# A change to a kernel

A Trainium2 kernel in Tile for eight cores. Each change is traced through the code before it is run; then its result is given, and at the end why.

## The inputs

From the reference program:

~~~python
D_MODEL = 1024
BATCH = 1
SEQ = 2048
DEPTH = 2
CTX_LEN = 256
GRID_W = 64
Q_BLOCK = 128
ROPE_THETA = 10000.0
EPS = 1e-6
MLA_HEADS = 6
MLA_Q_RANK = 256
MLA_KV_RANK = 128
MLA_NOPE = 64
MLA_ROPE = 32
MLA_V = 64
MLA_WIDTH = MLA_HEADS * MLA_V
GQA_HEADS = 6
GQA_KV_HEADS = 2
GQA_HEAD_DIM = 64
GQA_WIDTH = GQA_HEADS * GQA_HEAD_DIM
CONV_CH = 256
CONV_K = 31
MIX_WIDTH = MLA_WIDTH + GQA_WIDTH + CONV_CH
L_MLA_KV = 0
L_MLA_KR = L_MLA_KV + MLA_KV_RANK
L_GQA_K = L_MLA_KR + MLA_ROPE
L_GQA_V = L_GQA_K + GQA_KV_HEADS * GQA_HEAD_DIM
KV_COLS = L_GQA_V + GQA_KV_HEADS * GQA_HEAD_DIM
OFF_MLA_Q = 0
OFF_KV = OFF_MLA_Q + MLA_Q_RANK
OFF_GQA_Q = OFF_KV + KV_COLS
OFF_CONV = OFF_GQA_Q + GQA_WIDTH
OFF_GATE = OFF_CONV + 2 * CONV_CH
IN_COLS = OFF_GATE + MIX_WIDTH
kernel_name = "hybrid_mla_gqa_conformer_dit"
_drawn_inputs = setup_float32
def setup_float32(seed: int = 0) -> dict:
    key = jax.random.key(0)
    ks = jax.random.split(key, 24)
    f32 = jnp.float32
    nrm = lambda k, shape, s: jax.random.normal(k, shape, f32) * s
    L, D = DEPTH, D_MODEL
    return {
        'x': nrm(ks[0], (BATCH, SEQ, D), 1.0),
        'c': nrm(ks[1], (BATCH, D), 1.0),
        'ctx': nrm(ks[2], (BATCH, CTX_LEN, D), 1.0),
        'c_ctx': nrm(ks[3], (D,), 1.0),
        'norm_w': 1.0 + nrm(ks[4], (L, D), 0.05),
        'w_mod': nrm(ks[5], (L, D, 3 * D), 0.5 * D ** -0.5),
        'b_mod': nrm(ks[6], (L, 3 * D), 0.02),
        'w_in': nrm(ks[7], (L, D, IN_COLS), D ** -0.5),
        'mla_q_norm': 1.0 + nrm(ks[8], (L, MLA_Q_RANK), 0.05),
        'mla_w_uq': nrm(ks[9], (L, MLA_Q_RANK, MLA_HEADS * (MLA_NOPE + MLA_ROPE)), MLA_Q_RANK ** -0.5),
        'mla_kv_norm': 1.0 + nrm(ks[10], (L, MLA_KV_RANK), 0.05),
        'mla_w_ukv': nrm(ks[11], (L, MLA_KV_RANK, MLA_HEADS * (MLA_NOPE + MLA_V)), MLA_KV_RANK ** -0.5),
        'gqa_q_norm': 1.0 + nrm(ks[12], (L, GQA_HEAD_DIM), 0.05),
        'gqa_k_norm': 1.0 + nrm(ks[13], (L, GQA_HEAD_DIM), 0.05),
        'conv_dw_w': nrm(ks[14], (L, CONV_K, CONV_CH), CONV_K ** -0.5),
        'conv_dw_b': nrm(ks[15], (L, CONV_CH), 0.02),
        'conv_ln_w': 1.0 + nrm(ks[16], (L, CONV_CH), 0.05),
        'conv_ln_b': nrm(ks[17], (L, CONV_CH), 0.02),
        'conv_pw_w': nrm(ks[18], (L, CONV_CH, CONV_CH), CONV_CH ** -0.5),
        'conv_pw_b': nrm(ks[19], (L, CONV_CH), 0.02),
        'w_out': nrm(ks[20], (L, MIX_WIDTH, D), MIX_WIDTH ** -0.5),
        'final_norm_w': 1.0 + nrm(ks[21], (D,), 0.05),
    }
def setup_float32(seed=0):
    import zlib
    import numpy as np
    out = dict(_drawn_inputs(seed))
    spreads = {}
    factors = {'ctx': 8.0,
     'c_ctx': 7.48,
     'norm_w': 8.0,
     'b_mod': 6.087,
     'mla_q_norm': 8.0,
     'mla_w_uq': 4.122,
     'mla_kv_norm': 8.0,
     'gqa_q_norm': 8.0,
     'gqa_k_norm': 8.0,
     'conv_dw_b': 8.0,
     'conv_ln_w': 8.0,
     'conv_ln_b': 8.0,
     'conv_pw_b': 8.0}
    for name, (base, spread) in spreads.items():
        noise = np.random.default_rng([zlib.crc32(name.encode()), seed]).standard_normal(out[name].shape)
        drawn = base * np.exp(spread * noise) if base else spread * noise
        out[name] = __import__('jax').numpy.asarray(drawn.astype(out[name].dtype))
    for name, factor in factors.items():
        out[name] = (out[name] * factor).astype(out[name].dtype)
    return out
def setup_inputs():
    return {k: jnp.asarray(v).astype(jnp.bfloat16) for k, v in setup_float32(0).items()}
~~~

## The kernel

This version passes the check below. Parts that the changes do not touch are left out, as marked.

~~~python
import numpy as np
import concourse.bass as bass
from concourse import mybir
from concourse.masks import make_identity
F32, F16, BF16 = mybir.dt.float32, mybir.dt.float16, mybir.dt.bfloat16
AF, ALU, AX = mybir.ActivationFunctionType, mybir.AluOpType, mybir.AxisListType
ALL = ("core_a", "core_b", "hbm")
GROUPS = [list(range(8))]
EPS = 1e-6
KONE = 64.0
def input_shard_spec():
    return {
        "x": (None, ALL, None),
        "ctx": (None, ALL, None),
        "w_mod": (None, None, ALL),
    }
def _rope_tables():
    tab = np.zeros((8, 3, 128, 192), np.float32)
    def cs(dim, row, col):
        half = dim // 4
        fr = 10000.0 ** (-np.arange(half, dtype=np.float64) / half)
        ar, ac = row[:, None] * fr[None], col[:, None] * fr[None]
        c = np.concatenate([np.cos(ar), np.cos(ar), np.cos(ac), np.cos(ac)], 1)
        s = np.concatenate([-np.sin(ar), np.sin(ar), -np.sin(ac), np.sin(ac)], 1)
        return c, s
    for r in range(8):
        for t in range(2):
            pos = r * 256 + t * 128 + np.arange(128)
            c, s = cs(32, pos // 64, pos % 64)
            tab[r, t, :, 0:32], tab[r, t, :, 32:64] = c, s
            c, s = cs(64, pos // 64, pos % 64)
            tab[r, t, :, 64:128], tab[r, t, :, 128:192] = c, s
        tab[r, 2, :, 0:32] = 1.0
        tab[r, 2, :, 64:128] = 1.0
    return tab.reshape(24, 128, 192)
TILES = [(0, 128), (128, 128), (256, 32)]
def kernel(tc, ins, outs):
    nc = tc.nc
    out = outs[0]
    V, S, P, T, SY = nc.vector, nc.scalar, nc.gpsimd, nc.tensor, nc.sync
# ... lines 41 to 43 left out
    with es:
        cst = es.enter_context(tc.sbuf_pool(name="cst", bufs=1))
        wp = es.enter_context(tc.sbuf_pool(name="wp", bufs=1))
        st = es.enter_context(tc.sbuf_pool(name="st", bufs=2))
        kp = es.enter_context(tc.sbuf_pool(name="kp", bufs=1))
        dr = es.enter_context(tc.tile_pool(name="dr", bufs=1, space=bass.MemoryType.DRAM))
        pp = es.enter_context(tc.psum_pool(name="pp", bufs=2))
        cnt = [0]
        def ps_mm(dtype=F32, free=512):
            cnt[0] += 1
            return pp.tile([128, free], dtype, name=f"mm{cnt[0]}", tag="mm", bufs=3)
        def ps_st():
            cnt[0] += 1
            return pp.tile([128, 512], F32, name=f"st{cnt[0]}", tag="st", bufs=3)
        def ps_o(dtype=F32, free=512):
            cnt[0] += 1
            return pp.tile([128, free], dtype, name=f"po{cnt[0]}", tag="po", bufs=2)
        SLOT = {}
        for nm in ("xhat", "xb0", "xb1", "xb2", "gb0", "gb1", "ob"):
            SLOT[nm] = ("big4", 4096, 3)
        for nm in ("kv", "sq", "qb", "sqq", "q32", "ropeA", "ropeB", "gq", "gk", "h32", "otmp", "cx", "c32", "z", "junk", "ccv"):
            SLOT[nm] = ("mid", 2560, 8)
        for nm in ("th", "zz", "scp"):
            SLOT[nm] = ("sm", 1280, 5)
        for nm in ("h0", "h1", "KS0", "KS1", "pt"):
            SLOT[nm] = ("A", 4608, 5)
        def stage():
            t = stile([128, 2048], F16, "stg")
            return [t[:, q * 768:(q + 1) * 768].rearrange("p (h d) -> p h d", h=6) for q in range(2)]
        SLOT["stg"] = SLOT["diag"] = ("big4", 4096, 3)
        SLOT["fw"] = ("big4", 4096, 3)
        def stile(shape, dtype, tag, bufs=None):
            cnt[0] += 1
            if tag in SLOT:
                slot, size, bufs = SLOT[tag]
                es_ = mybir.dt.size(dtype)
                free = int(np.prod(shape[1:]))
                t = st.tile([128, size // es_], dtype, name=f"{tag}{cnt[0]}", tag=slot, bufs=bufs)
                v = t[0:shape[0], 0:free]
                if len(shape) == 3:
                    v = v.rearrange("p (a b) -> p a b", b=shape[2])
                return v
            return st.tile(shape, dtype, name=f"{tag}{cnt[0]}", tag=tag, bufs=bufs)
        id32 = cst.tile([128, 128], F32, name="id32")
        id16 = cst.tile([128, 128], F16, name="id16")
        idb = cst.tile([128, 128], BF16, name="idb")
        make_identity(nc, id32[:])
        V.tensor_copy(id16[:], id32[:])
        V.tensor_copy(idb[:], id32[:])
        mhalf = cst.tile([128, 16], F32, name="mhalf")
        V.memset(mhalf[:], -0.5)
        vec = cst.tile([102, 128], BF16, name="vec")
        row = {}
        at = 0
        for nm, n in (("c", 8), ("c_ctx", 8), ("norm_w", 16), ("b_mod", 48), ("mla_q_norm", 4),
                      ("mla_kv_norm", 2), ("conv_dw_b", 4), ("conv_ln_w", 4), ("conv_ln_b", 4), ("conv_pw_b", 4)):
            ap = ins[nm]
            flat = ap[:] if len(ap.shape) == 1 else ap[:, :].flatten()
            S.dma_start(out=vec[at:at + n, :], in_=flat.rearrange("(r p) -> r p", p=128))
            row[nm] = at
            at += n
        dww = cst.tile([124, 128], BF16, name="dww")
        S.dma_start(out=dww[:], in_=ins["conv_dw_w"][:, :, :].flatten().rearrange("(r p) -> r p", p=128))
        wmt = wp.tile([128, 8, 1024], BF16, name="wmt", tag="w_out", bufs=1)
        wm = [wmt[:].rearrange("p a b -> p (a b)")[:, l * 3072:(l + 1) * 3072].rearrange("p (k n) -> p k n", k=8) for l in range(2)]
        for l in range(2):
            SY.dma_start(out=wm[l], in_=ins["w_mod"][l, :, :].rearrange("(k p) n -> p k n", p=128))
        x = [cst.tile([n, 1024], F32, name=f"x{i}") for i, (o, n) in enumerate(TILES)]
        xb = [stile([n, 1024], BF16, f"xb{i}", bufs=1) for i, (o, n) in enumerate(TILES)]
        SY.dma_start(out=xb[0][:], in_=ins["x"][0, 0:128, :])
        SY.dma_start(out=xb[1][:], in_=ins["x"][0, 128:256, :])
        SY.dma_start(out=xb[2][:], in_=ins["ctx"][0, :, :])
        WG = ((256, 672), (1056, 1184, 1312, 1440), (1184, 1312, 1440, 1568), (0, 256), (672, 1056),
              (1568, 1952), (1952, 2336), (2336, 2592))
        def load_weights(l):
            src = ins["w_in"][l, :, :].rearrange("(k p) n -> p k n", p=128)
            wmap = {}
            def load_in(gs):
                for gi in gs:
                    g = WG[gi]
                    w = wp.tile([128, 8, 416], BF16, name=f"w{l}_{gi}", tag="w_in", bufs=3)
                    at_ = 0
                    for a, b in zip(g[::2], g[1::2]):
                        SY.dma_start(out=w[:, :, at_:at_ + b - a], in_=src[:, :, a:b])
                        wmap[a, b] = (w, at_ - a)
                        at_ += b - a
            def get(k, a, b):
                for (x0, x1), (w, sh) in wmap.items():
                    if x0 <= a and b <= x1:
                        return w[:, k, a + sh:b + sh]
                assert 0, (a, b)
            load_in((0, 1, 2))
            uq = wp.tile([128, 2, 576], BF16, name=f"uq{l}", tag="uq", bufs=1)
            SY.dma_start(out=uq[:], in_=ins["mla_w_uq"][l, :, :].rearrange("(k p) n -> p k n", p=128))
            ukv = wp.tile([128, 768], BF16, name=f"ukv{l}", tag="ukv", bufs=1)
            SY.dma_start(out=ukv[:], in_=ins["mla_w_ukv"][l, :, :])
            load_in((3, 4, 5, 6, 7))
            pw = wp.tile([128, 2, 256], BF16, name=f"pw{l}", tag="pw", bufs=2)
            SY.dma_start(out=pw[:], in_=ins["conv_pw_w"][l, :, :].rearrange("(k p) n -> p k n", p=128))
            return get, uq, ukv, pw
        def load_wout(l):
            wo = wp.tile([128, 8, 1024], BF16, name=f"wo{l}", tag="w_out", bufs=1)
            SY.dma_start(out=wo[:], in_=ins["w_out"][l, :, :].rearrange("(k p) n -> p k n", p=128))
            return wo
        wts = load_weights(0)
        rope = cst.tile([128, 3, 192], F32, name="rope")
        rtab = nc.inline_tensor(_rope_tables(), name="rope_tab")
        P.dma_start(out=rope[:], in_=rtab[bass.ds(pid * 3, 3), :, :].rearrange("t p f -> p t f"))
        gqw = cst.tile([128, 2, 2, 64], BF16, name="gqw")
        for j, nm in enumerate(("gqa_q_norm", "gqa_k_norm")):
            P.dma_start(out=gqw[:, j, :, :], in_=ins[nm][:, :].partition_broadcast(128))
        for i, (o, n) in enumerate(TILES):
            V.tensor_copy(x[i][:], xb[i][:])
        VT = cst.tile([128, 102], F32, name="VT")
        pv = ps_mm(BF16, 1024)
        T.transpose(pv[:, 0:102], vec[:], idb[0:102, 0:102])
        V.tensor_copy(VT[:], pv[:, 0:102])
        DWT = cst.tile([128, 2, 31, 2], F32, name="DWT")
        pv = ps_mm(BF16, 1024)
        T.transpose(pv[:, 0:124], dww[:], idb[0:124, 0:124])
        V.tensor_scalar(DWT[:].rearrange("p l t c -> p (l t c)"), pv[:, 0:124], 0.5, None, op0=ALU.mult)
        cc = VT[:, 0:16]
        th = cst.tile([128, 16], F32, name="cth")
        S.activation(th[:], cc, AF.Tanh, scale=0.5)
        sc = cst.tile([128, 16], F32, name="csc")
        V.scalar_tensor_tensor(sc[:], th[:], 1.0, cc, op0=ALU.add, op1=ALU.mult)
        V.tensor_scalar(sc[:], sc[:], 0.5, None, op0=ALU.mult)
        s4 = cst.tile([128, 8, 4], F16, name="s4")
        scv = sc[:].rearrange("p (s k) -> p k s", s=2)
        V.tensor_copy(s4[:, :, 0:2], scv)
        V.tensor_tensor(s4[:, :, 2:4], scv, s4[:, :, 0:2], op=ALU.subtract)
        modS = cst.tile([128, 3, 2, 2], F32, name="modS")
        modR = cst.tile([128, 8, 12], F32, name="modR")
        for l in range(2):
            pm = ps_mm()
            for j in range(3):
                for k in range(8):
# ... lines 181 to 184 left out
            V.tensor_copy(tmpm[:], pmv[:, :, 0:2])
            V.tensor_tensor(modS[:, :, l, :], pmv[:, :, 2:4], tmpm[:], op=ALU.add)
        def allgather(dst, src, pattern):
            with tc.collective(replica_groups=GROUPS, shared_outs=[dst], sems=1) as cc_:
                (recv,) = cc_.sems
                inc = cc_.remote_dma_broadcast_einops(dst, src, remote_sem=recv, repeat=pattern)
                cc_.wait_inc(recv, inc, acquire=[dst])
        allgather(modR[:], modS[:].rearrange("p j l s -> p (j l s)"), "R p f -> S p R f")
        MB = cst.tile([128, 24, 2, 2], F32, name="MB")
        modv = modR[:].rearrange("p r (j l s) -> p (r j) l s", j=3, l=2)
        bm = VT[:, row["b_mod"]:row["b_mod"] + 48].rearrange("p (l k) -> p k l", l=2)
        for s in range(2):
            V.tensor_tensor(MB[:, :, :, s], modv[:, :, :, s], bm, op=ALU.add)
        G = cst.tile([128, 2, 2, 8], F32, name="G")
        for l in range(2):
            for s in range(2):
                V.scalar_tensor_tensor(G[:, l, s, :], MB[:, 8:16, l, s], 1.0,
                                       VT[:, row["norm_w"] + 8 * l: row["norm_w"] + 8 * l + 8],
                                       op0=ALU.add, op1=ALU.mult)
        def gate_bcast(l, s):
            gb = stile([128, 1024], F32, f"gb{s}", bufs=1)
            for hh in range(2):
                pg = ps_mm()
                for j in range(4):
                    gc = stile([128, 128], F32, "gcol")
                    V.tensor_copy(gc[:], MB[:, 16 + hh * 4 + j, l, s:s + 1].broadcast_to([128, 128]))
                    T.matmul(pg[:, j * 128:(j + 1) * 128], gc[:], id32[:], start=True, stop=True)
                S.copy(gb[:, hh * 512:(hh + 1) * 512], pg[:])
            return gb
        def rstd_of(ss, n, w, scale):
            ms = stile([128, 8], F32, "ms")
            rs = stile([128, 8], F32, "rs", bufs=6)
            P.tensor_scalar(ms[0:n, 0:w], ss, scale, EPS, op0=ALU.mult, op1=ALU.add)
            P.tensor_tensor(rs[0:n, 0:w], ms[0:n, 0:w], mhalf[0:n, 0:w], op=ALU.pow)
            return rs[0:n, 0:w]
        KB = [kp.tile([128, 8, 288], F16, name=f"kb{i}") for i in range(6)]
        for i, kb in enumerate(KB):
            P.memset(kb[96:128, :, :], KONE if i < 4 else 0.0)
        kbn = [0, 0]
        negX = [cst.tile([128, 97], F16, name=f"negX{i}") for i in range(4)]
        for z in negX:
            P.memset(z[:], 0.0)
        nx = [0]
        HR = cst.tile([128, 10, 120], F16, name="HR")
        P.memset(HR[:], 0.0)
        def layer(l, wts):
            w, uq, ukv, pw = wts
            last = l == 1
            hilo = l == 0
            parts = 2 if hilo else 1
            hh = [stile([128, 8, 288], F16, f"h{i}", bufs=1) for i in range(parts)]
            xhs = []
            for i, (o, n) in enumerate(TILES):
                junk = stile([128, 1024], BF16, "junk", bufs=1)
                ss = stile([128, 1], F32, "ss", bufs=3)
                S.activation(junk[0:n, :], x[i][:], AF.Square, accum_out=ss[0:n, :])
                rs = rstd_of(ss[0:n, :], n, 1, 1.0 / 1024)
                xh = stile([128, 1024], F32, "xhat")
                V.tensor_scalar(xh[0:n, :], x[i][:], rs, None, op0=ALU.mult)
                xhs.append(xh)
            for k in range(8):
                pt = ps_mm()
                for i, (o, n) in enumerate(TILES):
                    T.transpose(pt[:, o:o + n], xhs[i][0:n, k * 128:(k + 1) * 128], id32[0:n, 0:n])
                for s, o, n in ((0, 0, 256), (1, 256, 32)):
                    if hilo or k % 2 == 0:
                        S.activation(hh[0][:, k, o:o + n], pt[:, o:o + n], AF.Identity,
                                     bias=MB[:, k, l, s:s + 1], scale=G[:, l, s, k:k + 1])
                    else:
                        V.tensor_scalar(hh[0][:, k, o:o + n], pt[:, o:o + n], G[:, l, s, k:k + 1],
                                        MB[:, k, l, s:s + 1], op0=ALU.mult, op1=ALU.add)
                if hilo:
                    h32 = stile([128, 288], F32, "h32")
                    for s, o, n in ((0, 0, 256), (1, 256, 32)):
                        V.tensor_scalar(h32[:, o:o + n], pt[:, o:o + n], G[:, l, s, k:k + 1],
                                        MB[:, k, l, s:s + 1], op0=ALU.mult, op1=ALU.add)
                    (P if k % 4 == 3 else V).tensor_tensor(hh[1][:, k, :], h32[:], hh[0][:, k, :], op=ALU.subtract)
            Cq = stile([128, 3, 2, 64], F32, "Cq", bufs=1)
# ... lines 263 to 273 left out
            def do_rope(src, n, nh, d, ct, stb, tag):
                A = stile([128, 6, 64], F32, "ropeA")
                B = stile([128, 6, 64], F32, "ropeB")
# ... lines 277 to 288 left out
            def inproj(ps, o, n, a, b, k_parts):
                for k in range(8):
                    for q in range(k_parts):
                        T.matmul(ps, hh[q][:, k, o:o + n], w(k, a, b), start=(k == 0 and q == 0),
                                 stop=(k == 7 and q == k_parts - 1))
            def normT(src, n, nk, rs, grow, gscale, res):
# ... lines 295 to 307 left out
                S.copy(chi[:, 0:nk, 0:n], c32[:, 0:nk, 0:n])
                if hilo:
                    V.tensor_tensor(clo[:, 0:nk, 0:n], c32[:, 0:nk, 0:n], chi[:, 0:nk, 0:n], op=ALU.subtract)
                res.extend([chi, clo][0:parts])
                yield
            def split(dst, src, sl):
                S.copy(dst[0][sl], src)
                if hilo:
                    V.tensor_tensor(dst[1][sl], src, dst[0][sl], op=ALU.subtract)
            def heads_T(stg, dst, n, o, h0, nh, rows):
                for q in range(parts):
                    r = rows[q]
                    pt = ps_o(F16, 1024)
                    for h in range(nh):
                        T.transpose(pt[0:r, h * n:(h + 1) * n], stg[q][0:n, h, 0:r], id16[0:n, 0:n])
                    (S.copy if q == 0 else V.tensor_copy)(dst[q][0:r, h0:h0 + nh, o:o + n],
                                                          pt[0:r, 0:nh * n].rearrange("p (h n) -> p h n", h=nh))
            def interleave(gens):
                gens = list(gens)
                while gens:
                    for g in list(gens):
                        try:
                            next(g)
                        except StopIteration:
                            gens.remove(g)
            KS = [stile([96, 8, 288], F16, f"KS{i}", bufs=1) for i in range(parts)]
            VS = stile([128, 2, 8, 65], F16, "VS", bufs=1)
            VCt = stile([32, 8, 65], F16, "VCt", bufs=1)
            VCS = stile([16, 2, 8, 65], F16, "VCS", bufs=1)
            P.memset(VS[:, :, :, 64:65], 1.0)
            P.memset(VCt[:, :, 64:65], 1.0)
            def kv_chain(i):
                o, n = TILES[i]
                ps = ps_mm()
                inproj(ps[0:n, 0:416], o, n, 256, 672, parts)
                kv = stile([128, 416], F32, "kv")
                S.copy(kv[0:n, :], ps[0:n, 0:416])
                yield
                sq = stile([128, 416], F32, "sq")
                ss = stile([128, 8], F32, "kss", bufs=3)
                V.tensor_tensor(sq[0:n, 0:288], kv[0:n, 0:288], kv[0:n, 0:288], op=ALU.mult)
                V.tensor_reduce(ss[0:n, 0:1], sq[0:n, 0:128], axis=AX.X, op=ALU.add)
                V.tensor_reduce(ss[0:n, 1:3], sq[0:n, 160:288].rearrange("p (g d) -> p g d", g=2), axis=AX.X, op=ALU.add)
                V.tensor_scalar(ss[0:n, 1:3], ss[0:n, 1:3], 2.0, None, op0=ALU.mult)
                rs = rstd_of(ss[0:n, 0:3], n, 3, 1.0 / 128)
                yield
                ct = []
                yield from normT(kv[0:n, 0:128], n, 1, rs[:, 0:1], row["mla_kv_norm"] + l, 1.0, ct)
                pks = []
                for g in range(2):
                    pk = ps_mm()
                    for q in range(parts):
                        T.matmul(pk[0:n, 0:384], ct[q][:, 0, 0:n], ukv[:, g * 384:(g + 1) * 384], start=(q == 0), stop=(q == parts - 1))
                    pks.append(pk[0:n, 0:384].rearrange("p (h d) -> p h d", h=3))
                vdst = VS[:, i, :, :] if i < 2 else VCt[:]
                stg = stage()
                for g in range(2):
                    split(stg, pks[g][:, :, 0:64], (slice(0, n), slice(g * 3, g * 3 + 3), slice(0, 64)))
                    S.copy(vdst[:, g * 3:g * 3 + 3, 0:64], pks[g][:, :, 64:128])
                P.tensor_copy(vdst[:, 6:8, 0:64], kv[0:n, 288:416].rearrange("p (g d) -> p g d", g=2))
                kr = do_rope(kv[0:n, 128:160].unsqueeze(1), n, 1, 32, rope[0:n, i, 0:32], rope[0:n, i, 32:64], "kr")
                split(stg, kr.broadcast_to([n, 6, 32]), (slice(0, n), slice(0, 6), slice(64, 96)))
                yield
                heads_T(stg, KS, n, o, 0, 6, (96, 96))
                yield
                stg = stage()
                for q in range(parts):
                    P.memset(stg[q][0:n, 0:2, 64:96], 0.0)
                gk = stile([128, 2, 64], F32, "gk")
                V.tensor_tensor(gk[0:n], kv[0:n, 160:288].rearrange("p (g d) -> p g d", g=2),
                                rs[:, 1:3].unsqueeze(2).broadcast_to([n, 2, 64]), op=ALU.mult)
                gr = do_rope(gk[0:n], n, 2, 64, Ck[0:n, i, 0, :], Ck[0:n, i, 1, :], "gk")
                split(stg, gr, (slice(0, n), slice(0, 2), slice(0, 64)))
                yield
                heads_T(stg, KS, n, o, 6, 2, (96, 96))
            interleave(kv_chain(i) for i in range(3))
            SY.dma_start(out=VCS[:, 0, :, :], in_=VCt[0:16])
            SY.dma_start(out=VCS[:, 1, :, :], in_=VCt[16:32])
            KD = [dr.tile([96, 8, 8 * 288], F16, name=f"KD{l}_{q}") for q in range(parts)]
            VX = cst.tile([128, 8, 1040], F16, name=f"VX{l}", tag="VX")
            VC = cst.tile([128, 1040], F16, name=f"VC{l}", tag="VC")
            for q in range(parts):
                allgather(KD[q][:, :, :], KS[q][:].rearrange("p h t -> p (h t)"), "R p f -> S p R f")
            allgather(VX[:], VS[:].rearrange("p a h d -> p (a h d)"), "R p f -> S p R f")
            allgather(VC[:], VCS[:].rearrange("p a h d -> p (a h d)"), "R p f -> S (R p) f")
            ntok = 256 if last else 288
            YC = stile([128, 2, 348], F16, "YC", bufs=1)
            if not last:
                P.memset(YC[:], 0.0)
            HB = stile([128, 2, 4, 15], F16, "HB", bufs=1)
            if last:
                P.memset(HB[:], 0.0)
            def chmajor(ps, a):
                for k in range(8):
                    T.matmul(ps, w(k, a, a + 128), hh[0][:, k, 0:ntok], start=(k == 0), stop=(k == 7))
            for c in range(2):
# ... lines 404 to 407 left out
                S.activation(th[:, 0:ntok], pg[:, 0:ntok], AF.Tanh, scale=0.5)
                V.scalar_tensor_tensor(YC[:, c, 15:271], th[:, 0:256], 1.0, pa[:, 0:256], op0=ALU.add, op1=ALU.mult)
                if not last:
                    V.scalar_tensor_tensor(YC[:, c, 301:333], th[:, 256:288], 1.0, pa[:, 256:288], op0=ALU.add, op1=ALU.mult)
            P.tensor_copy(HB[:, :, 0, :], YC[:, :, 15:30])
            P.tensor_copy(HB[:, :, 1, :], YC[:, :, 256:271])
            if not last:
                P.tensor_copy(HB[:, :, 2, :], YC[:, :, 301:316])
                P.tensor_copy(HB[:, :, 3, :], YC[:, :, 318:333])
            allgather(HR[:, 1:9, :], HB[:].rearrange("p c s t -> p (c s t)"), "R p f -> S p R f")
            gT = stile([128, 8, 288], F16, "gT", bufs=1)
            def gates(j):
                pg = ps_st()
                chmajor(pg[:, 0:ntok], 1568 + j * 128)
                th = stile([128, 288], F32, "th")
                S.activation(th[:, 0:ntok], pg[:, 0:ntok], AF.Tanh, scale=0.5)
                V.scalar_tensor_tensor(gT[:, j, 0:ntok], th[:, 0:ntok], 1.0, pg[:, 0:ntok], op0=ALU.add, op1=ALU.mult)
            QS = [stile([128, 12, 288], F16, f"QS{i}", bufs=1) for i in range(parts)]
            def q_chain(i):
                o, n = TILES[i]
                qb = stile([128, 640], F32, "qb")
                for a, b, w0 in ((0, 256, 0), (256, 640, 416)):
                    ps = ps_mm()
                    inproj(ps[0:n, 0:b - a], o, n, a + w0, b + w0, parts)
                    S.copy(qb[0:n, a:b], ps[0:n, 0:b - a])
                yield
                sq = stile([128, 640], F32, "sqq", bufs=1)
                ss = stile([128, 8], F32, "kss", bufs=3)
                V.tensor_tensor(sq[0:n, :], qb[0:n, :], qb[0:n, :], op=ALU.mult)
                V.tensor_reduce(ss[0:n, 0:1], sq[0:n, 0:256], axis=AX.X, op=ALU.add)
                V.tensor_reduce(ss[0:n, 1:7], sq[0:n, 256:640].rearrange("p (g d) -> p g d", g=6), axis=AX.X, op=ALU.add)
                V.tensor_scalar(ss[0:n, 1:7], ss[0:n, 1:7], 4.0, None, op0=ALU.mult)
                rs = rstd_of(ss[0:n, 0:7], n, 7, 1.0 / 256)
                yield
                ct = []
                yield from normT(qb[0:n, 0:256], n, 2, rs[:, 0:1], row["mla_q_norm"] + 2 * l, 96.0 ** -0.5, ct)
                q32 = stile([128, 6, 96], F32, "q32")
                for g in range(2):
                    pq = ps_mm()
                    for k in range(2):
                        for q in range(parts):
                            T.matmul(pq[0:n, 0:288], ct[q][:, k, 0:n], uq[:, k, g * 288:(g + 1) * 288],
                                     start=(k == 0 and q == 0), stop=(k == 1 and q == parts - 1))
                    S.copy(q32[0:n, g * 3:g * 3 + 3, :], pq[0:n, 0:288].rearrange("p (h d) -> p h d", h=3))
                yield
                stg = stage()
                split(stg, q32[0:n, :, 0:64], (slice(0, n), slice(0, 6), slice(0, 64)))
                qr = do_rope(q32[0:n, :, 64:96], n, 6, 32, rope[0:n, i, 0:32], rope[0:n, i, 32:64], "qr")
                split(stg, qr, (slice(0, n), slice(0, 6), slice(64, 96)))
                yield
                heads_T(stg, QS, n, o, 0, 6, (96, 96))
                yield
                stg = stage()
                P.memset(stg[parts - 1][0:n, :, 64:96], 0.0)
                gq = stile([128, 6, 64], F32, "gq")
                V.tensor_tensor(gq[0:n], qb[0:n, 256:640].rearrange("p (g d) -> p g d", g=6),
                                rs[:, 1:7].unsqueeze(2).broadcast_to([n, 6, 64]), op=ALU.mult)
                gr = do_rope(gq[0:n], n, 6, 64, Cq[0:n, i, 0, :], Cq[0:n, i, 1, :], "gq")
                split(stg, gr, (slice(0, n), slice(0, 6), slice(0, 64)))
                if hilo:
                    S.copy(stg[0][0:n, :, 64:128], gr)
                yield
                heads_T(stg, QS, n, o, 6, 6, (128, 96) if hilo else (96,))
            P.memset(QS[0][96:128, 0:6 if hilo else 12, :], 0.0)
            if hilo:
                P.memset(QS[1][96:128, :, :], 0.0)
            interleave(q_chain(i) for i in range(2 if last else 3))
            for j in range(8):
                gates(j)
            wo = load_wout(l)
            nwts = None if last else load_weights(1)
            for c in range(2):
                V.tensor_copy(YC[:, c, 0:15], HR[:, bass.ds(pid, 1), c * 60 + 15:c * 60 + 30].rearrange("p a t -> p (a t)"))
                V.tensor_copy(YC[:, c, 271:286], HR[:, bass.ds(pid + 2, 1), c * 60:c * 60 + 15].rearrange("p a t -> p (a t)"))
                if not last:
                    V.tensor_copy(YC[:, c, 286:301], HR[:, bass.ds(pid, 1), c * 60 + 45:c * 60 + 60].rearrange("p a t -> p (a t)"))
                    V.tensor_copy(YC[:, c, 333:348], HR[:, bass.ds(pid + 2, 1), c * 60 + 30:c * 60 + 45].rearrange("p a t -> p (a t)"))
            wd = 256 if last else 318
            CVs = {}
            def conv_pe(c):
                pc = ps_mm()
                dg = {}
                def diags(u):
                    dg[u] = stile([128, 16, 128], BF16, "diag")
                    for t in range(u * 16, min(31, u * 16 + 16)):
                        V.tensor_scalar(dg[u][:, t % 16, :], idb[:], DWT[:, l, t, c:c + 1], None, op0=ALU.mult)
                diags(0)
                yield
                diags(1)
                yield
                for t in range(31):
                    T.matmul(pc[:, 0:wd], dg[t // 16][:, t % 16, :], YC[:, c, t:t + wd], start=(t == 0), stop=(t == 30))
                    if t % 5 == 4 and t < 30:
                        yield
                CVs[c] = stile([128, 318], F32, "ccv")
                bcol = row["conv_dw_b"] + 2 * l + c
                S.activation(CVs[c][:, 0:wd], pc[:, 0:wd], AF.Identity, bias=VT[:, bcol:bcol + 1])
            yT = gT
            cT = stile([128, 2, 288], F16, "cT", bufs=1)
            def conv_ln(i):
                    o, n = TILES[i]
                    co = o if i < 2 else 286
                    pt = ps_mm()
                    for c in range(2):
                        T.transpose(pt[0:n, c * 128:(c + 1) * 128], CVs[c][:, co:co + n], id32[:])
# ... lines 513 to 531 left out
            def conv_pw():
                hb = stile([128, 2], F32, "hb")
                V.tensor_scalar(hb[:], VT[:, row["conv_pw_b"] + 2 * l:row["conv_pw_b"] + 2 * l + 2], 0.5, None, op0=ALU.mult)
                for m in range(2):
                    pc = ps_mm()
                    for c in range(2):
                        T.matmul(pc[:, 0:ntok], pw[:, c, m * 128:(m + 1) * 128], cT[:, c, 0:ntok], start=(c == 0), stop=(c == 1))
                    tmp = stile([128, 288], F32, "th")
                    S.activation(tmp[:, 0:ntok], pc[:, 0:ntok], AF.Identity, bias=hb[:, m:m + 1], scale=0.25)
                    V.tensor_tensor(yT[:, 6 + m, 0:ntok], tmp[:, 0:ntok], gT[:, 6 + m, 0:ntok], op=ALU.mult)
            KT, KC = {}, {}
            def load_one(kh, q):
# ... lines 544 to 552 left out
                kc = kp.tile([128, 2, 8, 16], F16, name=f"kc{cnt[0]}", tag=f"kc{q}", bufs=4 - 2 * q)
# ... lines 554 to 556 left out
            def load_hi(kh):
                if kh not in KT:
                    load_one(kh, 0)
            def load_lo(kh):
                if hilo and 1 not in KT[kh]:
                    load_one(kh, 1)
            O = {}
            def new_o(j):
                O[j] = [stile([n, 2, 64], F16, f"O{i}") for i, (o, n) in enumerate(TILES)]
            def finish_pair(j):
                for i, (o, n) in enumerate(TILES[0:2] if last else TILES):
                    pt = ps_mm(F16, 1024)
                    T.transpose(pt[:, 0:n], O[j][i][:].rearrange("p h d -> p (h d)"), id16[0:n, 0:n])
                    V.tensor_tensor(yT[:, j, o:o + n], pt[:, 0:n], gT[:, j, o:o + n], op=ALU.mult)
            def kvh(h):
                return h if h < 6 else 6 + (h - 6) // 3
            def neg_dve(mx, n):
                z = negX[nx[0] % 4]
                nx[0] += 1
                m1 = stile([128, 1], F32, "m1", bufs=4)
                V.tensor_reduce(m1[0:n], mx, axis=AX.X, op=ALU.max, negate=True)
                V.tensor_scalar(z[0:n, 96:97], m1[0:n], 1.0 / KONE, None, op0=ALU.mult)
                return z
            def neg_pe(h, z, n, o):
                pr = ps_mm()
                T.matmul(pr[0:97, 0:n], z[0:n, :], id16[0:n, 0:n], start=True, stop=True)
                V.tensor_copy(QS[1 if hilo and h >= 6 else 0][96:97, h, o:o + n], pr[96:97, 0:n])
            MX, NZ = {}, {}
            def s_part(h, j):
                kt = KT[kvh(h)][0]
                kr_ = 96 if hilo and h >= 6 else 128
                if j == 10:
                    ps = ps_mm()
                    T.matmul(ps[0:32, 0:256], QS[0][0:kr_, h, 256:288], kt[0:kr_, :, 256:288], start=True, stop=True)
                    NZ[h, 2] = neg_dve(ps[0:32, 0:256], 32)
                    return
                t, p = j // 5, j % 5
                if p == 0:
                    MX[t] = stile([128, 5], F32, "mx", bufs=4)
                mx = MX[t]
                q = QS[0][0:kr_, h, t * 128:(t + 1) * 128]
                ps = ps_mm()
                w_ = 512 if p < 4 else 256
                if p < 4:
                    T.matmul(ps[:, :], q, kt[0:kr_, 2 * p:2 * p + 2, 0:256], start=True, stop=True)
                else:
                    T.matmul(ps[:, 0:256], q, kt[0:kr_, :, 256:288], start=True, stop=True)
                if (last and p in (1, 3)) or (h >= 6 and p == 1):
                    sc = stile([128, 512], BF16, "scp")
                    sj = stile([128, 512], BF16, "scp")
                    S.copy(sc[:], ps[:, :])
                    V.tensor_scalar(sj[:], sc[:], 1.0, -3.0e38, op0=ALU.mult, op1=ALU.max, accum_out=mx[:, p:p + 1])
                else:
                    V.tensor_reduce(mx[:, p:p + 1], ps[:, 0:w_], axis=AX.X, op=ALU.max)
                if p == 4:
                    NZ[h, t] = neg_dve(mx[:], 128)
            def kchunk(kh, a_, rows, c):
                kt = KT[kh][a_]
                if c < 16:
                    return kt[0:rows, c // 2, (c % 2) * 128:(c % 2) * 128 + 128]
                a = c - 16
                return KC[kh, a_][0:rows, a, :, :].rearrange("p r t -> p (r t)")
            def vchunk(c, kh):
                if c < 16:
                    b = (c % 2) * 520 + kh * 65
                    return VX[:, c // 2, b:b + 65]
                b = (c - 16) * 520 + kh * 65
                return VC[:, b:b + 65]
            def st_mm(ps, kt, c, h, o, n):
                prods = [(0, 0)]
                if hilo:
                    prods = [(0, 1), (1, 0), (0, 0)] if h < 6 else [(1, 0), (0, 1)]
                for i, (a, b) in enumerate(prods):
                    T.matmul(ps, kchunk(kvh(h), a, 128, c), QS[b][:, h, o:o + n], start=(i == 0), stop=(i == len(prods) - 1))
            queue = []
            def pump(keep):
                while len(queue) > keep:
                    queue.pop(0)()
            def pv_group(h, g, pts, po):
                for c in (2 * g, 2 * g + 1):
                    for t in range(2):
                        T.matmul(po[:, t * 65:(t + 1) * 65], pts[c // 8][:, c % 8, t * 128:(t + 1) * 128],
                                 vchunk(c, kvh(h)), start=(c == 0 and t == 0), stop=(c == 17 and t == 1),
                                 skip_group_check=True)
            def pv_end(h, po, ptc):
                if ptc is not None:
                    for a in range(2):
                        T.matmul(po[0:32, 130:195], ptc[:, a * 32:(a + 1) * 32], vchunk(16 + a, kvh(h)),
                                 start=(a == 0), stop=(a == 1), skip_group_check=True)
                rz = stile([128, 4], F32, "rz")
                V.reciprocal(rz[:, 0:2], po[:, 0:130].rearrange("p (t d) -> p t d", t=2)[:, :, 64])
                for t in range(2):
                    V.tensor_scalar(O[h // 2][t][:, h % 2, :], po[:, t * 65:t * 65 + 64], rz[:, t:t + 1], 0.5, op0=ALU.mult, op1=ALU.mult)
                if ptc is not None:
                    V.reciprocal(rz[0:32, 2:3], po[0:32, 194:195])
                    V.tensor_scalar(O[h // 2][2][:, h % 2, :], po[0:32, 130:194], rz[0:32, 2:3], 0.5, op0=ALU.mult, op1=ALU.mult)
            def slot(idx, order, extra):
# ... lines 654 to 662 left out
                sp = list(range(10 if last else 11)) if idx + 2 < len(order) else []
                pts, po, ptc = [], ps_o(), None
                kt = KT[kvh(h)]
                for g in range(9):
# ... lines 667 to 674 left out
                    queue.append(lambda g=g: pv_group(h, g, pts, po))
                    for _ in range(2 if len(sp) > 9 - g else 1):
                        if sp:
                            s_part(order[idx + 2], sp.pop(0))
                    if g == 4 and not last:
                        ps = ps_mm()
                        for a in range(2):
                            st_mm(ps[:, a * 32:(a + 1) * 32], kt, 16 + a, h, 256, 32)
# ... lines 683 to 685 left out
                    if extra:
                        extra.pop(0)()
                if idx + 2 < len(order):
                    load_lo(kvh(order[idx + 2]))
                queue.append(lambda: pv_end(h, po, ptc))
                if h % 2 == 1:
                    queue.append(lambda: None)
                    queue.append(lambda: finish_pair(h // 2))
            order = list(range(12))
            with tc.manual_schedule(engines={mybir.EngineType.PE}):
                for a in range(3):
                    load_hi(kvh(order[a]))
                    if a < 2:
                        load_lo(kvh(order[a]))
                for a in range(2):
                    for j in range(10 if last else 11):
                        s_part(order[a], j)
                    if a == 0:
                        for t in range(2 if last else 3):
                            o, n = TILES[t]
                            neg_pe(order[0], NZ[order[0], t], n, o)
                for idx in range(12):
                    extra = []
                    if idx in (2, 3):
                        ge = conv_pe(idx - 2)
                        extra = [lambda: next(ge, None)] * 8 + [lambda: list(ge)]
                    elif idx == 4:
                        gens = [conv_ln(i) for i in range(2 if last else 3)]
                        for _ in range(2):
                            for ge in gens:
                                extra.append(lambda ge=ge: next(ge, None))
                    elif idx == 5:
                        extra = [lambda: None, conv_pw]
                    slot(idx, order, extra)
                pump(0)
            for i, (o, n) in enumerate(TILES[0:2] if last else TILES):
                if i != 1:
                    gb = gate_bcast(l, 0 if i < 2 else 1)
                for a in (0, 512):
                    ps = ps_mm()
                    for k in range(8):
                        T.matmul(ps[0:n, :], yT[:, k, o:o + n], wo[:, k, a:a + 512], start=(k == 0), stop=(k == 7))
                    tmp = stile([128, 512], F32, "otmp")
                    V.tensor_tensor(tmp[0:n], ps[0:n, :], gb[0:n, a:a + 512], op=ALU.mult)
                    P.tensor_tensor(x[i][:, a:a + 512], x[i][:, a:a + 512], tmp[0:n], op=ALU.add)
            return nwts
        nw = layer(0, wts)
        layer(1, nw)
        fw = stile([128, 1024], BF16, "fw")
        P.dma_start(out=fw[:], in_=ins["final_norm_w"][:].partition_broadcast(128))
        ob = stile([128, 2, 1024], BF16, "ob")
        for i in range(2):
            junk = stile([128, 1024], F32, "xhat")
            ss = stile([128, 1], F32, "ss", bufs=3)
            S.activation(junk[:], x[i][:], AF.Square, accum_out=ss[:])
            rs = rstd_of(ss[:], 128, 1, 1.0 / 1024)
            V.scalar_tensor_tensor(ob[:, i, :], x[i][:], rs, fw[:], op0=ALU.mult, op1=ALU.mult)
        od = dr.tile([8, 128, 2048], BF16, name="od")
        allgather(od[:, :, :], ob[:].rearrange("p i f -> p (i f)"), "R p f -> S R p f")
        for r in range(8):
            SY.dma_start(out=out[0, r * 256:(r + 1) * 256, :].rearrange("(i p) f -> p i f", p=128),
                         in_=od[r, :, :].rearrange("p (i f) -> p i f", i=2))
~~~

## The check

Each version is built for the chip and then run in the instruction-level simulator with its race detector on. The run must end, and the outputs must be finite and agree with the reference within bounds. A version can fail by a data race, a semaphore race, a deadlock, NaN or inf, wrong values, a read of memory that it has not written, or a refusal by the build. The simulator fills memory that was never written with NaN and refuses most reads of bytes that still belong to an earlier tile. Tile gives a tile its slot at its first write; tiles of one tag take their slots in the order in which the code first writes them, while other ready work may be reordered; a deadlock over slots is found when the kernel is built.

## Change 1, to the kernel above

~~~diff
--- before.py
+++ after.py
@@ -92,10 +92,13 @@
         V.tensor_copy(idb[:], id32[:])
         mhalf = cst.tile([128, 16], F32, name="mhalf")
         V.memset(mhalf[:], -0.5)
-        vec = cst.tile([102, 128], BF16, name="vec")
+        vecc = cst.tile([16, 128], BF16, name="vecc")
+        S.dma_start(out=vecc[0:8, :], in_=ins["c"][:, :].flatten().rearrange("(r p) -> r p", p=128))
+        S.dma_start(out=vecc[8:16, :], in_=ins["c_ctx"][:].rearrange("(r p) -> r p", p=128))
+        vec = cst.tile([86, 128], BF16, name="vec")
         row = {}
         at = 0
-        for nm, n in (("c", 8), ("c_ctx", 8), ("norm_w", 16), ("b_mod", 48), ("mla_q_norm", 4),
+        for nm, n in (("norm_w", 16), ("b_mod", 48), ("mla_q_norm", 4),
                       ("mla_kv_norm", 2), ("conv_dw_b", 4), ("conv_ln_w", 4), ("conv_ln_b", 4), ("conv_pw_b", 4)):
             ap = ins[nm]
             flat = ap[:] if len(ap.shape) == 1 else ap[:, :].flatten()
@@ -115,7 +118,7 @@
         SY.dma_start(out=xb[2][:], in_=ins["ctx"][0, :, :])
         WG = ((256, 672), (1056, 1184, 1312, 1440), (1184, 1312, 1440, 1568), (0, 256), (672, 1056),
               (1568, 1952), (1952, 2336), (2336, 2592))
-        def load_weights(l):
+        def load_weights(l, gate=None, first=0):
             src = ins["w_in"][l, :, :].rearrange("(k p) n -> p k n", p=128)
             wmap = {}
             def load_in(gs):
@@ -123,6 +126,8 @@
                     g = WG[gi]
                     w = wp.tile([128, 8, 416], BF16, name=f"w{l}_{gi}", tag="w_in", bufs=3)
                     at_ = 0
+                    if gate is not None and gi >= first:
+                        V.tensor_copy(w[:, 0, 0:1], gate)
                     for a, b in zip(g[::2], g[1::2]):
                         SY.dma_start(out=w[:, :, at_:at_ + b - a], in_=src[:, :, a:b])
                         wmap[a, b] = (w, at_ - a)
@@ -132,12 +137,12 @@
                     if x0 <= a and b <= x1:
                         return w[:, k, a + sh:b + sh]
                 assert 0, (a, b)
-            load_in((0, 1, 2))
+            load_in((0,))
             uq = wp.tile([128, 2, 576], BF16, name=f"uq{l}", tag="uq", bufs=1)
             SY.dma_start(out=uq[:], in_=ins["mla_w_uq"][l, :, :].rearrange("(k p) n -> p k n", p=128))
             ukv = wp.tile([128, 768], BF16, name=f"ukv{l}", tag="ukv", bufs=1)
             SY.dma_start(out=ukv[:], in_=ins["mla_w_ukv"][l, :, :])
-            load_in((3, 4, 5, 6, 7))
+            load_in((1, 2, 3, 4, 5, 6, 7))
             pw = wp.tile([128, 2, 256], BF16, name=f"pw{l}", tag="pw", bufs=2)
             SY.dma_start(out=pw[:], in_=ins["conv_pw_w"][l, :, :].rearrange("(k p) n -> p k n", p=128))
             return get, uq, ukv, pw
@@ -145,7 +150,6 @@
             wo = wp.tile([128, 8, 1024], BF16, name=f"wo{l}", tag="w_out", bufs=1)
             SY.dma_start(out=wo[:], in_=ins["w_out"][l, :, :].rearrange("(k p) n -> p k n", p=128))
             return wo
-        wts = load_weights(0)
         rope = cst.tile([128, 3, 192], F32, name="rope")
         rtab = nc.inline_tensor(_rope_tables(), name="rope_tab")
         P.dma_start(out=rope[:], in_=rtab[bass.ds(pid * 3, 3), :, :].rearrange("t p f -> p t f"))
@@ -154,15 +158,19 @@
             P.dma_start(out=gqw[:, j, :, :], in_=ins[nm][:, :].partition_broadcast(128))
         for i, (o, n) in enumerate(TILES):
             V.tensor_copy(x[i][:], xb[i][:])
-        VT = cst.tile([128, 102], F32, name="VT")
+        VC_ = cst.tile([128, 16], F32, name="VCv")
         pv = ps_mm(BF16, 1024)
-        T.transpose(pv[:, 0:102], vec[:], idb[0:102, 0:102])
-        V.tensor_copy(VT[:], pv[:, 0:102])
+        T.transpose(pv[:, 0:16], vecc[:], idb[0:16, 0:16])
+        V.tensor_copy(VC_[:], pv[:, 0:16])
+        VT = cst.tile([128, 86], F32, name="VT")
+        pv = ps_mm(BF16, 1024)
+        T.transpose(pv[:, 0:86], vec[:], idb[0:86, 0:86])
+        V.tensor_copy(VT[:], pv[:, 0:86])
         DWT = cst.tile([128, 2, 31, 2], F32, name="DWT")
         pv = ps_mm(BF16, 1024)
         T.transpose(pv[:, 0:124], dww[:], idb[0:124, 0:124])
         V.tensor_scalar(DWT[:].rearrange("p l t c -> p (l t c)"), pv[:, 0:124], 0.5, None, op0=ALU.mult)
-        cc = VT[:, 0:16]
+        cc = VC_[:]
         th = cst.tile([128, 16], F32, name="cth")
         S.activation(th[:], cc, AF.Tanh, scale=0.5)
         sc = cst.tile([128, 16], F32, name="csc")
@@ -189,7 +197,9 @@
                 (recv,) = cc_.sems
                 inc = cc_.remote_dma_broadcast_einops(dst, src, remote_sem=recv, repeat=pattern)
                 cc_.wait_inc(recv, inc, acquire=[dst])
+        modI = modS
         allgather(modR[:], modS[:].rearrange("p j l s -> p (j l s)"), "R p f -> S p R f")
+        wts = load_weights(0, modR[:, 0, 0:1], 1)
         MB = cst.tile([128, 24, 2, 2], F32, name="MB")
         modv = modR[:].rearrange("p r (j l s) -> p (r j) l s", j=3, l=2)
         bm = VT[:, row["b_mod"]:row["b_mod"] + 48].rearrange("p (l k) -> p k l", l=2)
@@ -219,7 +229,7 @@
             return rs[0:n, 0:w]
         KB = [kp.tile([128, 8, 288], F16, name=f"kb{i}") for i in range(6)]
         for i, kb in enumerate(KB):
-            P.memset(kb[96:128, :, :], KONE if i < 4 else 0.0)
+            V.memset(kb[96:128, :, :], KONE if i < 4 else 0.0)
         kbn = [0, 0]
         negX = [cst.tile([128, 97], F16, name=f"negX{i}") for i in range(4)]
         for z in negX:
@@ -345,8 +355,8 @@
                 yield
                 sq = stile([128, 416], F32, "sq")
                 ss = stile([128, 8], F32, "kss", bufs=3)
-                V.tensor_tensor(sq[0:n, 0:288], kv[0:n, 0:288], kv[0:n, 0:288], op=ALU.mult)
-                V.tensor_reduce(ss[0:n, 0:1], sq[0:n, 0:128], axis=AX.X, op=ALU.add)
+                S.activation(sq[0:n, 0:128], kv[0:n, 0:128], AF.Square, accum_out=ss[0:n, 0:1])
+                S.activation(sq[0:n, 160:288], kv[0:n, 160:288], AF.Square)
                 V.tensor_reduce(ss[0:n, 1:3], sq[0:n, 160:288].rearrange("p (g d) -> p g d", g=2), axis=AX.X, op=ALU.add)
                 V.tensor_scalar(ss[0:n, 1:3], ss[0:n, 1:3], 2.0, None, op0=ALU.mult)
                 rs = rstd_of(ss[0:n, 0:3], n, 3, 1.0 / 128)
@@ -386,10 +396,6 @@
             KD = [dr.tile([96, 8, 8 * 288], F16, name=f"KD{l}_{q}") for q in range(parts)]
             VX = cst.tile([128, 8, 1040], F16, name=f"VX{l}", tag="VX")
             VC = cst.tile([128, 1040], F16, name=f"VC{l}", tag="VC")
-            for q in range(parts):
-                allgather(KD[q][:, :, :], KS[q][:].rearrange("p h t -> p (h t)"), "R p f -> S p R f")
-            allgather(VX[:], VS[:].rearrange("p a h d -> p (a h d)"), "R p f -> S p R f")
-            allgather(VC[:], VCS[:].rearrange("p a h d -> p (a h d)"), "R p f -> S (R p) f")
             ntok = 256 if last else 288
             YC = stile([128, 2, 348], F16, "YC", bufs=1)
             if not last:
@@ -414,7 +420,15 @@
             if not last:
                 P.tensor_copy(HB[:, :, 2, :], YC[:, :, 301:316])
                 P.tensor_copy(HB[:, :, 3, :], YC[:, :, 318:333])
-            allgather(HR[:, 1:9, :], HB[:].rearrange("p c s t -> p (c s t)"), "R p f -> S p R f")
+            sends = [(KD[q][:, :, :], KS[q][:].rearrange("p h t -> p (h t)"), "R p f -> S p R f") for q in range(parts)]
+            sends += [(VX[:], VS[:].rearrange("p a h d -> p (a h d)"), "R p f -> S p R f"),
+                      (VC[:], VCS[:].rearrange("p a h d -> p (a h d)"), "R p f -> S (R p) f"),
+                      (HR[:, 1:9, :], HB[:].rearrange("p c s t -> p (c s t)"), "R p f -> S p R f")]
+            with tc.collective(replica_groups=GROUPS, shared_outs=[d for d, _, _ in sends], sems=len(sends)) as cc_:
+                incs = [cc_.remote_dma_broadcast_einops(d, a, remote_sem=sm, repeat=pat)
+                        for (d, a, pat), sm in zip(sends, cc_.sems)]
+                for (d, a, pat), sm, inc in zip(sends, cc_.sems, incs):
+                    cc_.wait_inc(sm, inc, acquire=[d])
             gT = stile([128, 8, 288], F16, "gT", bufs=1)
             def gates(j):
                 pg = ps_st()
@@ -433,8 +447,8 @@
                 yield
                 sq = stile([128, 640], F32, "sqq", bufs=1)
                 ss = stile([128, 8], F32, "kss", bufs=3)
-                V.tensor_tensor(sq[0:n, :], qb[0:n, :], qb[0:n, :], op=ALU.mult)
-                V.tensor_reduce(ss[0:n, 0:1], sq[0:n, 0:256], axis=AX.X, op=ALU.add)
+                S.activation(sq[0:n, 0:256], qb[0:n, 0:256], AF.Square, accum_out=ss[0:n, 0:1])
+                S.activation(sq[0:n, 256:640], qb[0:n, 256:640], AF.Square)
                 V.tensor_reduce(ss[0:n, 1:7], sq[0:n, 256:640].rearrange("p (g d) -> p g d", g=6), axis=AX.X, op=ALU.add)
                 V.tensor_scalar(ss[0:n, 1:7], ss[0:n, 1:7], 4.0, None, op0=ALU.mult)
                 rs = rstd_of(ss[0:n, 0:7], n, 7, 1.0 / 256)
@@ -468,14 +482,12 @@
                     S.copy(stg[0][0:n, :, 64:128], gr)
                 yield
                 heads_T(stg, QS, n, o, 6, 6, (128, 96) if hilo else (96,))
-            P.memset(QS[0][96:128, 0:6 if hilo else 12, :], 0.0)
+            V.memset(QS[0][96:128, 0:6 if hilo else 12, :], 0.0)
             if hilo:
-                P.memset(QS[1][96:128, :, :], 0.0)
+                V.memset(QS[1][96:128, :, :], 0.0)
             interleave(q_chain(i) for i in range(2 if last else 3))
-            for j in range(8):
-                gates(j)
             wo = load_wout(l)
-            nwts = None if last else load_weights(1)
+            nwts = None if last else load_weights(1, HR[:, 1, 0:1])
             for c in range(2):
                 V.tensor_copy(YC[:, c, 0:15], HR[:, bass.ds(pid, 1), c * 60 + 15:c * 60 + 30].rearrange("p a t -> p (a t)"))
                 V.tensor_copy(YC[:, c, 271:286], HR[:, bass.ds(pid + 2, 1), c * 60:c * 60 + 15].rearrange("p a t -> p (a t)"))
@@ -700,6 +712,8 @@
                 for a in range(2):
                     for j in range(10 if last else 11):
                         s_part(order[a], j)
+                        if j in (1, 4, 7, 9):
+                            gates(a * 4 + (1, 4, 7, 9).index(j))
                     if a == 0:
                         for t in range(2 if last else 3):
                             o, n = TILES[t]
@@ -734,14 +748,20 @@
         fw = stile([128, 1024], BF16, "fw")
         P.dma_start(out=fw[:], in_=ins["final_norm_w"][:].partition_broadcast(128))
         ob = stile([128, 2, 1024], BF16, "ob")
+        fin = [cst.tile([128, 8, 1024], BF16, name="fin0", tag="VX"),
+               wp.tile([128, 8, 1024], BF16, name="fin1", tag="w_out", bufs=1)]
         for i in range(2):
             junk = stile([128, 1024], F32, "xhat")
             ss = stile([128, 1], F32, "ss", bufs=3)
             S.activation(junk[:], x[i][:], AF.Square, accum_out=ss[:])
             rs = rstd_of(ss[:], 128, 1, 1.0 / 1024)
             V.scalar_tensor_tensor(ob[:, i, :], x[i][:], rs, fw[:], op0=ALU.mult, op1=ALU.mult)
-        od = dr.tile([8, 128, 2048], BF16, name="od")
-        allgather(od[:, :, :], ob[:].rearrange("p i f -> p (i f)"), "R p f -> S R p f")
-        for r in range(8):
-            SY.dma_start(out=out[0, r * 256:(r + 1) * 256, :].rearrange("(i p) f -> p i f", p=128),
-                         in_=od[r, :, :].rearrange("p (i f) -> p i f", i=2))
+        with tc.collective(replica_groups=GROUPS, shared_outs=[f[:] for f in fin], sems=2) as cc_:
+            incs = [cc_.remote_dma_broadcast_einops(fin[i][:], ob[:, i, :], remote_sem=cc_.sems[i], repeat="R p f -> S p R f")
+                    for i in range(2)]
+            for i in range(2):
+                cc_.wait_inc(cc_.sems[i], incs[i], acquire=[fin[i][:]])
+        ov = out[0, :, :].rearrange("(r i p) f -> i p r f", r=8, i=2)
+        for i in range(2):
+            for g in range(2):
+                SY.dma_start(out=ov[i, :, g * 4:g * 4 + 4, :], in_=fin[i][:, g * 4:g * 4 + 4, :])
~~~

### Trace

1. Hunks in order.
- `vec` splits into `vecc` [16,128] and `vec` [86,128]; the `row` offsets change.
- `load_weights` gains `gate`/`first`: a V copy into `w[:, 0, 0:1]`. `uq` and `ukv` now load after group 0. The layer-0 call moves behind the `modR` gather.
- `VC_` [128,16] is new, `VT` has 86 columns, and `cc` reads `VC_`. `modI` is unused.
- KB memsets and QS memsets move from P to V.
- Squares in `kv_chain` and `q_chain` move to S with `accum_out`.
- The gathers of KD, VX, VC and HR become one collective with `len(sends)` semaphores.
- `load_weights(1, HR[:, 1, 0:1])`; `gates` moves into the manual PE block.
- The output goes to `fin0` (tag VX) and `fin1` (tag w_out), with two sends and four DMAs.

2. Vector rows. 16+48+4+2+4+4+4+4 = 86, which matches `vec`, `idb[0:86, 0:86]` and `VT`. `row["norm_w"]` is 0 and `row["b_mod"]` is 16, so `VT[:, 16:64]` holds `b_mod`. All shown uses go through `row`. The old `VT[:, 0:16]` had one shown reader, `cc`, now `VC_[:]`; its columns 0..7 are c and 8..15 c_ctx, as `"p (s k) -> p k s"` expects. Growth: vecc adds 256 B per partition, VCv adds 64 B, VT loses 64 B. The SBUF total cannot be formed because parts of the kernel are left out.

3. Gated weights, layer 0. For gi = 1..7, `V.tensor_copy(w[:, 0, 0:1], gate)` converts F32 [128,1] to BF16 in SBUF, a legal copy. The first DMA of each group starts at `at_ = 0` and covers k = 0, column 0, so the marker is overwritten, and the two writes overlap and are ordered. `modR` is written by the gather in the lines just above, so the gate reads initialised data. Groups 1 and 2 have a second DMA at column 128 that does not overlap the marker; it belongs to the same tile. No marker byte survives into a matmul.

4. Slots of `w_in` (3) in layer 0. Groups 0,1,2 take the three slots; 3 follows the release of 0 (kv_chain), 4 that of 1 and 5 that of 2 (conv channels), 6 that of 3 and 7 that of 4 (q_chain). Could a V copy for group 3 block V ahead of the kv_chain work that frees group 0? Work that is not ready is not placed first; other ready V work goes ahead, and first writes within a tag keep code order. The old DMAs for group 3 had the same slot dependence. The manual block's `gates` needs groups 5, 6, 7 (columns 1568 to 2592), whose releasing matmuls are in conv and q_chain, all before the block.

5. Layer 1's weights. `w1_0` needs the slot of `w0_5`, whose readers are `gates(0..2)`, now inside the manual block and after `load_weights(1, ...)` in code. Is this a cycle? Nothing in layer 0's block reads `w1_0`, and the manual order covers PE only. The earlier text already left `w1_3` waiting for layer 1's kv_chain, beyond the block, so a load written before the block may settle after it.

6. The HR gate. `w1_6` and `w1_7` copy `HR[:, 1, 0:1]`; in code they precede layer 1's collective, which writes `HR[:, 1:9, :]`. That write must therefore wait for those reads. The chain: collective ← copy into `w1_7` ← release of `w1_4` ← layer 1 `q_chain` first stage, which stands after the collective in code. Does `q_chain` need the collective? Its first stage is `inproj(... w(k, a, b))` from `hh` and `S.copy(qb...)`. `qb` is in tag mid, whose earlier tiles are kv_chain and normalisation temporaries, none read by a send. The sends read KS, VS, VCS and HB, in other tags. PSUM `mm` tiles are evacuated by S and V. `w1_3` needs kv_chain done, `w1_4` and `w1_5` need conv done, and none of these reads HR, KD or VX of layer 1. So q_chain's projections can be placed before the collective, then `w1_6`, `w1_7`, then the collective: delayed, but acyclic. The QS memset on V needs layer 0's QS, finished earlier. In layer 0 the gate is `modR`, never written again, so no such chain exists there.

7. Merged collective. Layer 0 has 5 sends and 5 semaphores, layer 1 has 4 and 4. Each `sm` pairs with one broadcast and one `wait_inc`, so one send's increments cannot meet another's wait. KS, VS, VCS and HB are all written above the new position. HB's last writer is a `P.tensor_copy` directly above. Removed waits: the old individual waits with `acquire` on KD, VX, VC and HR; each reappears in the second loop. Between the old place and the new, the shown code reads none of those destinations; lines 404 to 407 are unprinted.

8. Square on S. `accum_out=ss[0:n, 0:1]` is F32, and the output `sq` gets columns 0:128 and 160:288; the V reduce reads only 160:288. In q_chain 0:256 and 256:640 are written, and 256:640 is read. Columns 0, 1:3 and 1:7 of `ss` are all written before `rstd_of`. The accumulator form already serves an unseeded `ss` in the norm step.

9. Moved memsets. KB's and QS's rows 96:128 are 32 partitions from 96, in SBUF, with no inputs; V may write them. The QS memsets still precede the q_chain writes of rows 0:128 and 0:96 in code.

10. Gates in the block. The j values 1, 4, 7, 9 occur in both `range(11)` and `range(10)`: a = 0 gives gates 0..3 and a = 1 gives 4..7, all eight. First readers of `gT` are `conv_pw` at idx 5 and `finish_pair` in the slots, all later. Does `hh[0]` live too long in tag A (5 slots)? In layer 0 h0, h1, KS0 and KS1 hold four; `pt` is for `slot()`, part of which is left out, and every gate precedes slot 0 in PE order. PSUM tag st has three buffers, each freed by S then V without later PE work; `th` in sm is freed by the V product into `gT`. The s_part tiles free by V or S likewise, so a PE wait here has a live producer.

11. Output. fin0 is 8·1024·2 = 16384 B against VX's 8·1040·2 = 16640 B; fin1 equals `wo` at 16384 B. Both are after their last readers: VX in the pv groups of layer 1, `wo` in the last projection. Source [128,1024] to [128,8,1024] fits `"R p f -> S p R f"`. Row r·256 + i·128 + p equals the view `(r i p)`; g = 0,1 covers r = 0..3 and 4..7, so all 2048 rows are written once. Two semaphores serve two sends. Big4 order fw, xhat, ob, xhat: the first xhat's only access is the Square, so a slot comes free for the fourth.

12. Weighing. No wrong index, missing writer or shared semaphore was found. The riskiest new access is the `HR[:, 1, 0:1]` read by the late `w1_6`/`w1_7` gates, which makes layer 1's collective wait for q_chain; the `inproj` line, which reads only `hh` and groups 3 and 4, closes the loop without a cycle. Residual risk lies in how the builder places that deferral. The forecast is a pass.

Verdict before the run: it passes the check (chance of passing: 81 in 100).

### Result

The version passed the check.

## Why change 1 passed

A near version read memory that it had not written, or went out of bounds:

~~~text
concourse.bass_interp.WorkerFailure: Worker process crashed during simulation: 1 (exit code 1), 2 (exit code 1), 3 (exit code 1), 4 (exit code 1), 5 (exit code 1), 6 (exit code 1), 7 (exit code 1), 8 (exit code 1)
Worker 1 raised RuntimeError: Attempt to read data for sbuf tensor gT906_4274 (id: 528) accessed memory that's potentially conflicting with
- gT131_806 (line 86, id: 142)
(The other workers' errors are in this exception's `raised`, and on stderr.)
~~~

From that version to this one:

~~~diff
--- before.py
+++ after.py
@@ -713,6 +713,6 @@
                     for j in range(10 if last else 11):
                         s_part(order[a], j)
-                        if j % 3 == 1:
-                            gates(a * 4 + j // 3)
+                        if j in (1, 4, 7, 9):
+                            gates(a * 4 + (1, 4, 7, 9).index(j))
                     if a == 0:
                         for t in range(2 if last else 3):
~~~

The likeliest place to break was the spreading of the eight `gates` calls over the `s_part` loop, whose length differs by layer: `range(10 if last else 11)`. The line that keeps it right is `if j in (1, 4, 7, 9):`. All four values lie in both ranges, so a = 0 gives `gates(0..3)` and a = 1 gives `gates(4..7)` in either layer.

The near version used `if j % 3 == 1:` with `a * 4 + j // 3`. In layer 0, j = 1, 4, 7, 10 gives all eight. In layer 1, j stops at 9, so only 0, 1, 2 and 4, 5, 6 run, and `gT[:, 3, ...]` and `gT[:, 7, ...]` have no write before their first reads. `gT` has `bufs=1`, so layer 1's tile lies on the bytes of layer 0's. The message names a read of `gT906_4274` that conflicts with `gT131_806`, which fits.

The message names no row or reader. The first is likely `conv_pw`, which reads `gT[:, 6 + m, 0:ntok]` at idx 5, before `finish_pair(3)`.

The deciding rule, that most reads of bytes still belonging to an earlier tile are refused, comes from the check and the message. A chip run of either version is not run.

The trace in hindsight. The forecast was right. Step 10 decided it: the j values "occur in both `range(11)` and `range(10)`", and a = 0 and a = 1 make "all eight". It closes the very risk that the near version fails on, though step 12 called the late `HR[:, 1, 0:1]` read the riskiest access.

The pass settles for the simulator the doubt of steps 4 to 6 about slot order and the delayed layer 1 collective; step 5's "may settle after it" was a guess. Step 7 leaned on unprinted lines 404 to 407, and step 10 touched the partly omitted `slot`.

To carry over. When calls that fill a tile are spread over another loop by its index, list the indices for every length that loop takes, and confirm that each slice is still written before its reader.
